# A change to a kernel

A Trainium2 kernel in raw Bass. Each change is traced through the code before it is run; then its result is given, and at the end why.

## The inputs

From the reference program:

~~~python
D_MODEL = 2048
BATCH = 1
SEQ = 256
DEPTH = 1
HEAD_DIM = 64
MIX_WIDTH = D_MODEL
SWA_WIDTH = 3 * MIX_WIDTH // 8
SWA_HEADS = SWA_WIDTH // HEAD_DIM
SWA_KV_HEADS = SWA_HEADS // 3
SWA_GROUP = SWA_HEADS // SWA_KV_HEADS
WINDOW = 128
SWA_BLOCK = 128
REL_BUCKETS = 32
REL_MAX_DIST = 128
GLA_WIDTH = 3 * MIX_WIDTH // 8
GLA_HEADS = 4
GLA_DV = GLA_WIDTH // GLA_HEADS
GLA_DK = GLA_DV // 2
GLA_LOWRANK = 16
GLA_CHUNK = 64
GATE_NORMALIZER = 16.0
GATE_LOG_MIN = -1.0
SB_WIDTH = MIX_WIDTH - SWA_WIDTH - GLA_WIDTH
SB_HEADS = SB_WIDTH // HEAD_DIM
SB_BLOCK = 128
D_FF = 4 * D_MODEL
RMS_EPS = 1e-6
NEG_INF = -1e30
PROJ_SIZES = (
    SWA_WIDTH, SWA_KV_HEADS * HEAD_DIM, SWA_KV_HEADS * HEAD_DIM,
    GLA_HEADS * GLA_DK, GLA_HEADS * GLA_DK, GLA_WIDTH, GLA_WIDTH, GLA_LOWRANK,
    SB_WIDTH, SB_WIDTH, SB_WIDTH,
)
PROJ_WIDTH = sum(PROJ_SIZES)
HEAD_DIM_2 = 128
N_Q_HEADS = 8
N_KV_HEADS = 2
GQA_GROUP = N_Q_HEADS // N_KV_HEADS
ATTN_WIDTH = N_Q_HEADS * HEAD_DIM_2
def setup_inputs(seed=0):
    out = dict(first_inputs(seed))
    for name, value in second_inputs(seed + 1).items():
        if name != "x":
            out[name + "_2"] = value
    return out
def setup_inputs(seed=0):
    import zlib
    import numpy as np
    out = dict(_drawn_inputs(seed))
    spreads = {}
    factors = {'swa_sinks': 4.109,
     'gla_gate_b': 4.218,
     'gla_norm': 3.739,
     'sb_out_norm': 2.838,
     'rel_bias_table_2': 8.0,
     'b_ada_2': 2.762,
     'pre_norm_g_2': 8.0,
     'post_norm_g_2': 8.0,
     'attn_sink_2': 8.0,
     'pool_scale_2': 8.0,
     'b_merge_2': 39.248,
     'swa_out_norm': 2.961}
    for name, (base, spread) in spreads.items():
        noise = np.random.default_rng([zlib.crc32(name.encode()), seed]).standard_normal(out[name].shape)
        drawn = base * np.exp(spread * noise) if base else spread * noise
        out[name] = __import__('jax').numpy.asarray(drawn.astype(out[name].dtype))
    for name, factor in factors.items():
        out[name] = (out[name] * factor).astype(out[name].dtype)
    return out
~~~

## The kernel

This version passes the check below. Parts that the changes do not touch are left out, as marked.

~~~python
import math
from contextlib import ExitStack
import numpy as np
import concourse.bass as bass
from concourse import mybir
from concourse.alu_op_type import AluOpType as ALU
P = 128
D_MODEL = 2048
TOK = 256
NT = TOK // P
KC = D_MODEL // P
NW = 512
D_FF = 4 * D_MODEL
EPS = 1e-6
NEG = -1e30
HD = 64
SWA_HEADS, SWA_KV, SWA_GROUP, SWA_W = 12, 4, 3, 768
GLA_HEADS, GLA_DK, GLA_DV, GLA_RANK, GLA_CHUNK = 4, 96, 192, 16, 64
SB_HEADS, SB_W = 8, 512
Q_HEADS2, KV_HEADS2, HD2 = 8, 2, 128
POOL_SIZES = (2, 4, 8, 16)
PGW = 256
BUCKETS = 32
WINDOW = 128
TAB = 512
BUCKET_ROWS = BUCKETS + 1
RAW, SPLIT, AHEAD = 8, 4, 3
SUB = 2
WARM_UP = (2, 3, 4)
ADA_W = 3 * D_MODEL // 4
V_MIX, V_MLP, V_PRE, V_GAIN, V_C, V_POOL, V_FIN, V_MER, V_COLS = 0, 16, 32, 48, 64, 80, 88, 104, 136
C_ID, C_TRI, C_REV, C_SUFFIX, C_STRICT, C_NEG, C_ONES, C_CHUNK = range(8)
def constants():
    a, b = np.arange(P)[:, None], np.arange(P)[None, :]
    same = (a // GLA_CHUNK) == (b // GLA_CHUNK)
    chunk = np.zeros((P, P))
    chunk[:, 0], chunk[:, 1] = np.arange(P) < GLA_CHUNK, np.arange(P) >= GLA_CHUNK
    mats = [a == b, (a <= b) & same, (a > b) & same, a >= b, a < b,
            np.where(a < b, 0.0, NEG), np.ones((P, P)), chunk]
    mats = np.stack([np.asarray(m, np.float32) for m in mats], 1)
    def buckets(n, exact, span):
        f = np.float32
        ratio = np.log(np.maximum(n, 1).astype(f) / f(exact)).astype(f) / f(math.log(WINDOW / exact))
        large = exact + (ratio * f(span - exact)).astype(np.int32)
        return np.where(n < exact, n, np.minimum(large, span - 1))
    dist = np.arange(TAB) - (TOK - 1)
    one = np.zeros((2, BUCKET_ROWS, TAB), np.float32)
    causal = np.where((dist >= 0) & (dist < WINDOW), buckets(np.maximum(dist, 0), BUCKETS // 2, BUCKETS), BUCKETS)
    half = BUCKETS // 2
    both = np.where(-dist > 0, half, 0) + buckets(np.abs(dist), half // 2, half)
    both = np.where(np.abs(dist) <= WINDOW, both, BUCKETS)
    one[0, causal, np.arange(TAB)] = 1.0
    one[1, both, np.arange(TAB)] = 1.0
    one = np.ascontiguousarray(one.transpose(1, 0, 2))
    pool = np.zeros((TOK, len(POOL_SIZES), TOK), np.float32)
    for g, w in enumerate(POOL_SIZES):
        for t in range(TOK):
            lo, hi = max(t - w // 2, 0), min(t + w // 2, TOK)
            pool[lo:hi, g, t] = np.float32(1.0) / np.float32(hi - lo)
            pool[t, g, t] -= 1.0
    return mats, one, pool
SWA_END = SWA_W + 2 * SWA_KV * HD
BLR_AT = SWA_END + 2 * GLA_HEADS * GLA_DK + 2 * GLA_HEADS * GLA_DV
SB_AT = BLR_AT + GLA_RANK
TAIL_AT = SWA_END + 4 * NW
ALL = tuple(range(KC // SUB))
IN_COLS = [(0, NW), (NW, NW), (2 * NW, SWA_END - 2 * NW),
# ... lines 68 to 72 left out
def straight_subs():
    def block(w, col, n, pairs, lhs, bank, first=True, last=True, turned=0):
        return [(w, P * SUB * p, col, n, lhs, SUB * p, bank, first and k == 0, last and k == len(pairs) - 1, turned)
                for k, p in enumerate(pairs)]
    first = []
    for b, (col, n) in enumerate(IN_COLS):
        first += block("w_in", col, n, ALL, "X", b % 2)
    swa_sb, gla = (0, 1, 2, 6, 7), (3, 4, 5)
    first += block("w_out", 0, NW, swa_sb, "X", 1, last=False)
    first += block("w_out", NW, NW, swa_sb, "X", 0, last=False)
    first += block("w_out", 0, NW, gla, "X", 1, first=False)
    first += block("w_out", NW, NW, gla, "X", 0, first=False)
    first += block("w_out", 2 * NW, NW, ALL, "X", 1)
    first += block("w_out", 3 * NW, NW, ALL, "X", 0)
    third = []
    for b, (col, n) in enumerate(IN2_COLS):
        third += block("w_in_2", col, n, ALL, "Y", (b + 1) % 2, turned=IN2_TURNED[b])
    fifth = []
    for n in range(4):
        fifth += block("w_out_2", n * NW, NW, ALL, "M", n % 2)
    return {"P1": first, "P3": third, "P5": fifth}
STRAIGHT = straight_subs()
QUARTERS = 4
MLP_SUBS, MERGE_SUBS = 8 * len(ALL), 3 * len(ALL)
PHASE = {}
_at = 0
for _name, _n, _turns in (("P1", len(STRAIGHT["P1"]), None), ("P2", MLP_SUBS, QUARTERS),
# ... lines 100 to 103 left out
SUBS = _at
OUT_AT = 8 * len(IN_COLS)
STAGES = []
def stage(phase, slot, name, P=0, A=0, D=0, G=0):
    STAGES.append((phase, slot, name, dict(P=P, A=A, D=D, G=G)))
# ... lines 109 to 119 left out
for _g, _s in enumerate((24, 30, 36)):
# ... lines 121 to 170 left out
for _n, _s in enumerate((100, 103, 111, 119)):
    stage("P1", _s, f"out{_n}", D=2)
    stage("P1", min(_s + 2, 119), f"res_T{_n}", P=2, A=2, D=2)
    stage("P1", min(_s + 2, 119), f"out_sq{_n}", A=2)
    if _n == 1:
        stage("P1", _s + 3, "ada_zero", G=1)
for _j in range(4):
    stage("P2", 8 * _j + 7, f"up{_j}", A=1, D=1)
    stage("P2", 8 * _j + 8, f"hid{_j}", A=1, D=1)
stage("P2", 34, "mlp_rms", D=3)
for _n in range(4):
    stage("P2", 39 + 8 * _n, f"down{_n}", A=4, D=4)
stage("P2", 63, "ada_sum", P=1)
stage("P2", 63, "ada_put", A=1)
stage("P3", -1, "mod", P=1, D=1)
stage("P3", -1, "fin_stat", D=3, G=1)
stage("P3", -1, "h2_T0", P=4, A=4, D=12)
stage("P3", 0, "h2_scale", D=4)
for _k in range(4):
    stage("P3", 2 + _k, f"h2_T{_k + 1}", P=1, A=1, D=2)
stage("P3", 7, "inb0", A=1)
stage("P3", 8, "gate_row", D=1)
stage("P3", 10, "x_fin0", D=1)
stage("P3", 12, "x_fin1", D=1)
stage("P3", 15, "inb1", A=1)
for _g, _s in enumerate((17, 24, 31, 38)):
# ... lines 197 to 219 left out
for _n in range(4):
# ... lines 221 to 225 left out
    for phase, (_, _, turns) in PHASE.items():
# ... lines 227 to 238 left out
BASE, TURN, BY_SLOT = counts()
assert [s[:2] for s in STAGES] == sorted([s[:2] for s in STAGES]), "stages in the order of their slots"
def step(e, name, k, turn=None):
    phase, before_, steps = BASE[name]
    assert 0 <= k <= steps[e], (e, name, k)
    n = before_[e] + k
    return n if turn is None else turn * TURN[phase][e] + n
def done(e, name, turn=None):
    return step(e, name, BASE[name][2][e], turn)
def program(nc, t, out):
    f32, f32r = mybir.dt.float32, mybir.dt.float32r
    ACT = mybir.ActivationFunctionType
    AX = mybir.AxisListType
    ctx = ExitStack()
    with ctx:
        def sem(name):
            return ctx.enter_context(nc.semaphore(name))
        KB = 1024
        base = (nc.sbuf_base + 31) // 32 * 32
        room = nc.sbuf_usable_end - base
        ctx.enter_context(nc.sbuf_tensor("fence", [P, room // 4 - 16], f32))
        def put(name, at, shape, dt=f32):
            size = (4 * int(np.prod(shape[1:])) + 31) // 32 * 32
            assert at + size <= room - 64, (name, at, size, room)
            return nc.alloc_sbuf_tensor_at(name, shape, dt, offset=base + at), at + size
        raw, at = put("raw", 0, [P, RAW, SUB, NW])
        w_hi, at = put("w_hi", at, [P, SPLIT, SUB, NW], f32r)
        w_lo, at = put("w_lo", at, [P, SPLIT, SUB, NW], f32r)
        x, at = put("x_res", at, [P, NT, D_MODEL])
        X_AT = at
        x_hi, at = put("X_hi", at, [P, KC, TOK], f32r)
        x_lo, at = put("X_lo", at, [P, KC, TOK], f32r)
        mats, at = put("mats", at, [P, 8, P])
        vecs, at = put("vecs_sb", at, [P, V_COLS])
        stat, at = put("stat", at, [P, 96])
        small, at = put("small", at, [P, 96])
        half, at = put("minus_half", at, [P, 8])
        cs, at = put("c_silu", at, [P, KC])
        ada_v, at = put("ada_v", at, [P, 2, KC])
        pre_g, at = put("pre_gain", at, [P, KC])
        sinks, at = put("sinks", at, [P, SWA_HEADS + Q_HEADS2])
        nsinks, at = put("nsinks", at, [P, SWA_HEADS + Q_HEADS2])
        AR = at
        Y_AT = (room - 64 - 32 * KB) // 32 * 32
        y_hi, _ = put("Y_hi", Y_AT, [P, KC, TOK], f32r)
        y_lo, _ = put("Y_lo", Y_AT + 16 * KB, [P, KC, TOK], f32r)
        swa, at = put("swa", AR, [P, NT, SWA_END])
        sbp, at = put("sbp", at, [P, NT, 3 * SB_W])
        gla, at = put("gla", at, [P, NT, SB_AT - SWA_END])
        M1_AT = at
        bias1, at = put("bias1", M1_AT, [P, SWA_HEADS, TOK])
        HT_AT = at
        heads_T, at = put("heads_T", HT_AT, [HD, 16, TOK])
        PR_AT = at
        probs, at = put("probs", PR_AT, [P, 1536])
        probs_T, at = put("probs_T", at, [P, 1536])
        soft, at = put("soft", at, [P, 1536])
        assert at <= room - 64, (at, room)
        onehot, _ = put("onehot_sb", PR_AT, [BUCKET_ROWS, 2, TAB])
        rel, _ = put("rel_sb", PR_AT + 4 * KB, [BUCKET_ROWS, SWA_HEADS + Q_HEADS2])
        tab, _ = put("tab_sb", PR_AT + 8 * KB, [SWA_HEADS, 2, TAB])
        GW = GLA_HEADS * GLA_DK
        GV = GLA_HEADS * GLA_DV
        lg, at = put("log_gate", M1_AT, [P, NT, GW])
        e_dec, at = put("e_dec", at, [P, NT, GW])
        e_inv, at = put("e_inv", at, [P, NT, GW])
        e_end, at = put("e_end", at, [P, NT, GW])
        assert at <= HT_AT
        qd_T, at = put("qd_T", HT_AT, [GLA_DK, NT, GLA_HEADS, P])
        ki_T, at = put("ki_T", at, [GLA_DK, NT, GLA_HEADS, P])
        sc_T, at = put("sc_T", at, [P, NT, GLA_HEADS, P])
        blr_T, at = put("blr_T", at, [GLA_RANK + 1, TOK])
        gw, at = put("gw_sb", at, [GLA_RANK + 1, GW])
        dec, at = put("decay", at, [GLA_DK, GLA_HEADS, 2 * NT])
        assert at <= PR_AT
        state, at = put("state", PR_AT, [GLA_DK, 3, GLA_HEADS, GLA_DV])
        k_inv, at = put("k_inv", PR_AT + 9 * KB, [P, NT, GW])
        ada_w, at = put("ada_w", AR, [P, 2, ADA_W])
        hid, at = put("hid", at, [P, NT, NW])
        x_nf, at = put("x_nf", at, [P, NT, NW])
        norm_f, at = put("norm_f", at, [P, D_MODEL])
        mod, _ = put("mod_rows", at, [2 * KC, P])
        acc, at = put("ada_acc", at + 6 * KB, [P, QUARTERS * ADA_W])
        row, at = put("gate_row", at - 4 * D_MODEL, [P, D_MODEL])
        assert at <= Y_AT, (at, Y_AT)
        y_n, _ = put("y_n", X_AT, [P, NT, D_MODEL])
        tmp_T, _ = put("tmp_T", X_AT + 16 * KB, [P, 4, NW])
# ... lines 326 to 332 left out
        ya, at = put("ya", AR, [P, Q_HEADS2, TOK])
        v2, at = put("v2", at, [P, NT, KV_HEADS2 * P])
        probs2_T, at = put("probs2_T", AR + 12 * KB, [P, 4, 2, P])
        ga, at = put("ga", at, [P, 8, TOK])
        yp, _ = put("yp", at, [P, 8, TOK])
        u, at = put("u", at, [P, NT, 1024])
        post, _ = put("post_gain", at, [P, D_MODEL])
        gp, at = put("gp", at, [P, 8, TOK])
        pool_m, at = put("pool_m", at, [P, NT, 4, TOK])
        sig, _ = put("sig", AR, [P, 2, 4, TOK])
        m_hi, at = put("M_hi", AR + 16 * KB, [P, KC, TOK], f32r)
        m_lo, at = put("M_lo", at, [P, KC, TOK], f32r)
        o_sb, _ = put("o_sb", AR, [P, NT, D_MODEL])
        sq, _ = put("sq", X_AT, [P, NT, NW])
        G = ctx.enter_context(nc.psum_tensor("G", [P, 2, NT, NW], f32))
        S = ctx.enter_context(nc.psum_tensor("S", [P, 4, NW], f32))
        mod_row = nc.dram_tensor("mod_scratch", (2 * D_MODEL,), f32, kind="Internal").ap()
        scratch = nc.dram_tensor("bias_scratch", (SWA_HEADS + Q_HEADS2, TAB), f32, kind="Internal").ap()
        ident = mats[:, C_ID, :]
        OPER = {"X": (x_hi, x_lo), "Y": (y_hi, y_lo), "M": (m_hi, m_lo)}
# ... lines 353 to 356 left out
        pe_side, act_side, dve_side, pool_side = (sem(n) for n in ("pe_side", "act_side", "dve_side", "pool_side"))
        SIDE = dict(P=pe_side, A=act_side, D=dve_side, G=pool_side)
        x_in = [sem(f"x_in{k}") for k in range(4)]
        ident_in, vecs_in, mod_out, mod_in = (sem(n) for n in ("ident_in", "vecs_in", "mod_out", "mod_in"))
        const_in, gate_w_in, table_in, tab_out, bias1_in, bias2_in = (sem(n) for n in (
            "const_in", "gate_w_in", "table_in", "tab_out", "bias1_in", "bias2_in"))
        bada_in, norm_f_in, post_in, pool_in, grp_in = (sem(n) for n in (
            "bada_in", "norm_f_in", "post_in", "pool_in", "grp_in"))
        ada_in = [sem(f"ada_in{k}") for k in range(2)]
        ada_free = sem("ada_free")
        c_ready, setup = sem("c_ready"), sem("setup")
        out_done = sem("out_done")
        zeros_ready = sem("zeros_ready")
        def enter(eng, name, turn=None):
            phase, before_, _ = BASE[name]
            for e in "PADG":
                if before_[e]:
                    n = before_[e]
                    eng.wait_ge(SIDE[e], n if turn is None else turn * TURN[phase][e] + n)
# ... lines 376 to 394 left out
        def count(s, loop, k=0):
            return s + k if loop is None else loop[0] * loop[1] + s + k
        def x_chunks(name):
            k = int(name[-1])
            return list(range(4 * k, 4 * k + 4))
        def mix_chunks(name):
            return {"0": [0, 1, 2, 3, 4, 5, 12, 13], "1": [14, 15], "2": list(range(6, 12))}[name[-1]]
        def last_chunks(name):
            k = int(name[-1])
            return list(range(8)) if k == 0 else [2 * k + 6, 2 * k + 7]
        def chunked(tile):
            return tile[:, :, :].rearrange("p a (c q) -> p (a c) q", q=TOK)
        block = ctx.enter_context(nc.Block())
        def width(s):
            a0, n0, _ = PHASE["P1"]
            return STRAIGHT["P1"][s][3] if s < a0 + n0 else NW
        @block.sync
        def _(sp):
            def load(s, loop, w, row0, col, n):
                if s >= RAW:
                    sp.wait_ge(lo_ready, count(s, loop, 1 - RAW))
                k = s % RAW
                sp.dma_start(raw[:, k, :, 0:n], w[row0:row0 + P * SUB, col].rearrange("(c p) n -> p c n", p=P)
                             ).then_inc(raw_in[k], 16)
            def load_dyn(s, loop, w, row0, col):
                sp.wait_ge(lo_ready, count(s, loop, 1 - RAW))
                k = s % RAW
                sp.dma_start(raw[:, k, :, :], w[row0, col].rearrange("(c p) n -> p c n", p=P)
                             ).then_inc(raw_in[k], 16)
            def load_x(k):
                sp.dma_start(x[:, :, NW * k:NW * (k + 1)], t["x"][:, NW * k:NW * (k + 1)]
                             .rearrange("(t p) n -> p t n", p=P)).then_inc(x_in[k], 16)
            def straight(phase):
                at0 = PHASE[phase][0]
                for s, (w, row0, col, n, *_r) in enumerate(STRAIGHT[phase]):
                    if phase == "P1" and s in (1, 3, 5):
                        load_x((s + 1) // 2)
                    load(at0 + s, None, t[w], row0, slice(col, col + n), n)
            sp.dma_start(mats[:, C_ID, :], t["mats"][:, C_ID, :]).then_inc(ident_in, 16)
            load_x(0)
            sp.dma_start(vecs[:, :], t["vecs"]).then_inc(vecs_in, 16)
            straight("P1")
            at0, n, turns = PHASE["P2"]
            with sp.Fori(0, turns) as i:
                for s in range(n):
# ... lines 440 to 443 left out
                    else:
                        load_dyn(at0 + s, (i, n), t["w_mlp_out"], bass.ds(i * D_MODEL + P * SUB * p, P * SUB),
                                 slice(NW * (b - 4), NW * (b - 3)))
                    if s % 4 == 3:
                        v = s // 4
                        sp.wait_ge(ada_free, i * 32 + 2 * v + 2)
                        sp.dma_start(ada_w[:, v % 2, :], t["w_ada_2"][P * v:P * (v + 1), bass.ds(i * ADA_W, ADA_W)]).then_inc(ada_in[v % 2], 16)
            straight("P3")
            at0, n, turns = PHASE["P4"]
# ... lines 453 to 460 left out
            for k in range(8):
                sp.wait_ge(dve_side, step("D", "fin", k + 1))
                tt, c = k % 2, slice(NW * (k // 2), NW * (k // 2 + 1))
                sp.dma_start(out[P * tt:P * (tt + 1), c], o_sb[:, tt, c]).then_inc(out_done, 16)
            sp.wait_ge(out_done, 128)
        @block.tensor
        def _(pe):
            def swap(out_, in_):
                return nc.tensor.transpose(out_, in_, ident)
# ... lines 470 to 499 left out
            def warm_up(n):
                for _ in range(n):
                    nc.tensor.matmul(S[:, 3, :], soft[:, 0:P], soft[:, 0:NW], start=True, stop=True)
            waits = {}
            def need(phase, s, e, value):
                waits.setdefault((phase, s), []).append((SIDE[e], value))
# ... lines 506 to 577 left out
            def turn_chunks(name, src, chunks, i=None, gain=None):
                enter(pe, name.replace("res_T", "out"), i)
                for k in range(len(chunks) // 2):
                    if name.startswith("res_T"):
                        pe.wait_ge(dve_side, step("D", name.replace("res_T", "out"), k + 1))
                    if k >= 4:
                        pe.wait_ge(act_side, step("A", name, k - 3, i))
                        pe.wait_ge(dve_side, step("D", name, k - 3, i))
                    if name == "h2_T0":
                        pe.wait_ge(dve_side, step("D", name, k + 1))
                    for c in range(2):
                        f = src(chunks[2 * k + c])
                        for tt in range(NT):
                            ins = swap(S[:, k % 4, TOK * c + P * tt:TOK * c + P * (tt + 1)], f(tt))
                    ins.then_inc(pe_side, 1)
            def cols(tile, at=0):
                return lambda c: (lambda tt: tile[:, tt, P * (c - at):P * (c - at + 1)])
            def stages(name, i):
                if not BASE[name][2]["P"]:
                    return
                if name.startswith("x_T"):
                    pe.wait_ge(ident_in, 16)
                    pe.wait_ge(x_in[int(name[-1])], 16)
                    turn_chunks(name, cols(x), x_chunks(name))
# ... lines 602 to 611 left out
                if name.startswith("h2_T"):
                    return turn_chunks(name, cols(y_n), last_chunks(name))
                if name == "mod":
                    pe.wait_ge(mod_in, 16)
                    pe.wait_ge(dve_side, step("D", "down2", 2, QUARTERS - 1))
                    nc.tensor.transpose(G[:, 1, 0, 0:2 * KC], mod[:, :], mats[0:2 * KC, C_ID, 0:2 * KC]).then_inc(pe_side, 1)
                    for _ in range(WARM_UP[2]):
                        nc.tensor.matmul(G[:, 1, 1, :], mats[:, C_ONES, :], norm_f[:, 0:NW], start=True, stop=True)
                    return
                enter(pe, "up0" if name == "ada_sum" else name, i)
                if name == "bias_tab":
                    pe.wait_ge(table_in, 48)
                    nc.tensor.matmul(S[0:SWA_HEADS, 0, :], rel[:, 0:SWA_HEADS], onehot[:, 0, :], start=True, stop=True)
                    nc.tensor.matmul(S[0:Q_HEADS2, 1, :], rel[:, SWA_HEADS:], onehot[:, 1, :],
                                     start=True, stop=True).then_inc(pe_side, 1)
                elif name[:5] in ("swa_T", "sb_T0", "sb_T1"):
                    src, h0 = (swa, 8 * int(name[-1])) if name[0:3] == "swa" else (sbp, 8 * int(name[-1]))
# ... lines 629 to 748 left out
                                ins = nc.tensor.matmul(S[r, b_, c_], qd_T[:, tt, h, r], state[:, n - 1, h, :],
                                                       start=False, stop=True, skip_group_check=True)
                    ins.then_inc(pe_side, 1)
                elif name == "ada_sum":
                    pe.wait_ge(ada_free, i * 32 + 4 + 32)
                    for k in range(3):
                        a = i * ADA_W + NW * k
                        ins = nc.tensor.matmul(S[:, k, :], mats[:, C_ONES, :], acc[:, bass.ds(a, NW)],
                                               start=True, stop=True)
                    ins.then_inc(pe_side, 1)
                elif name[:5] == "win_L":
                    g = int(name[-1])
                    tt, h0 = g % 2, 4 * (g // 2)
# ... lines 762 to 800 left out
        def _(act):
            def main(s, loop, slot, *_r):
                k = s % RAW
                n = width(s)
                v = 16 * (s // RAW + 1)
                act.wait_ge(raw_in[k], v if loop is None else loop[0] * (16 * loop[1] // RAW) + v)
                if s >= SPLIT:
                    act.wait_ge(used, count(s, loop, 1 - SPLIT))
                nc.scalar.activation(w_hi[:, s % SPLIT, :, 0:n], raw[:, k, :, 0:n], ACT.Copy).then_inc(hi_ready, 1)
            def halves(name, dst, chunks, i=None, gain=None):
                enter(act, name, i)
                if name == "x_T0":
                    act.wait_ge(vecs_in, 16)
                for k in range(len(chunks) // 2):
                    act.wait_ge(pe_side, step("P", name, k + 1, i))
                    c = chunks[2 * k]
                    if name in ("mix_T0", "mix_T1"):
                        act.wait_ge(used, OUT_AT - len(ALL) + c // SUB + 1)
                    src = S[:, k % 4, :].rearrange("p (c q) -> p c q", c=2)
                    if gain is None:
                        nc.scalar.activation(dst[:, c:c + 2, :], src, ACT.Copy).then_inc(act_side, 1)
                    else:
                        for d in range(2):
                            ins = nc.scalar.activation(dst[:, c + d, :], src[:, d, :], ACT.Copy,
                                                       scale=vecs[:, gain + c + d:gain + c + d + 1])
                        ins.then_inc(act_side, 1)
            def mean_square(name, tile, n, col):
                flat = S[:, :, :].rearrange("p a b -> p (a b)")
                for tt in range(NT):
                    if tt:
                        act.wait_ge(act_side, step("A", name, tt))
                    nc.scalar.activation(flat[:, 0:n], tile(tt), ACT.Square, scale=n ** -0.5,
                                         accum_out=stat[:, col + tt:col + tt + 1]).then_inc(act_side, 1)
            def stages(name, i):
# ... lines 835 to 964 left out
                elif name[:2] == "up":
                    b = int(name[2:])
                    act.wait_ge(used, count(PHASE["P2"][0], (i, MLP_SUBS), 8 * (b + 1)))
                    nc.scalar.activation(hid[:, :, :], G[:, (b + 1) % 2, :, :], ACT.Relu).then_inc(act_side, 1)
                elif name[:3] == "hid":
                    b = int(name[3:])
                    nc.scalar.activation(x_hi[:, 4 * b:4 * b + 4, :], chunked(hid), ACT.Copy).then_inc(act_side, 1)
                elif name == "ada_put":
                    act.wait_ge(pe_side, done("P", "ada_sum", i))
                    nc.scalar.activation(acc[:, bass.ds(i * ADA_W, ADA_W)], S[:, 0:3, :].rearrange("p a b -> p (a b)"),
                                         ACT.Copy).then_inc(act_side, 1)
                elif name[:4] == "down":
                    n = int(name[4:])
                    for k in range(4):
# ... lines 979 to 1035 left out
        def _(dve):
            def main(s, loop, slot, phase=None, i=None, local=None):
                k, n = s % RAW, width(s)
                dve.wait_ge(hi_ready, count(s, loop, 1))
                nc.vector.tensor_tensor(w_lo[:, s % SPLIT, :, 0:n], raw[:, k, :, 0:n], w_hi[:, s % SPLIT, :, 0:n],
                                        ALU.subtract).then_inc(lo_ready, 1)
                if phase == "P2" and local % 2 == 0:
                    v, hf = local // 4, (local // 2) % 2
                    if local == 0:
                        dve.wait_ge(bada_in, 16)
                    if hf == 0:
                        dve.wait_ge(ada_in[v % 2], i * 128 + 16 * (v // 2 + 1))
                    dve.wait_ge(ada_free, i * 32 + 2 * v + hf + 3)
                    wide_ = ADA_W // 2
                    a = acc[:, bass.ds(i * ADA_W + wide_ * hf, wide_)]
                    nc.vector.scalar_tensor_tensor(a, ada_w[:, v % 2, wide_ * hf:wide_ * (hf + 1)], cs[:, v:v + 1], a,
                                                   ALU.mult, ALU.add).then_inc(ada_free, 1)
            def halves(name, hi, lo, chunks, i=None, gain=None):
                enter(dve, name, i)
                if name == "x_T0":
                    dve.wait_ge(vecs_in, 16)
                for k in range(len(chunks) // 2):
                    dve.wait_ge(act_side, step("A", name, k + 1, i))
                    c = chunks[2 * k]
                    src = S[:, k % 4, :].rearrange("p (c q) -> p c q", c=2)
                    if gain is None:
                        nc.vector.tensor_tensor(lo[:, c:c + 2, :], src, hi[:, c:c + 2, :],
                                                ALU.subtract).then_inc(dve_side, 1)
                    else:
                        for d in range(2):
                            ins = nc.vector.scalar_tensor_tensor(
                                lo[:, c + d, :], src[:, d, :], vecs[:, gain + c + d:gain + c + d + 1],
                                hi[:, c + d, :], ALU.mult, ALU.subtract)
                        ins.then_inc(dve_side, 1)
            def rms_sum():
                nc.vector.tensor_reduce(stat[:, 56:58], stat[:, 48:56].rearrange("p (t n) -> p t n", t=2), axis=AX.X,
                                        op=ALU.add).then_inc(dve_side, 1)
                dve.wait_ge(dve_side, step("D", "o3", 1))
                nc.vector.tensor_scalar(stat[:, 58:60], stat[:, 56:58], EPS, None, ALU.add).then_inc(dve_side, 1)
            def wide(ap, n):
                return ap.unsqueeze(2).broadcast_to([ap.shape[0], ap.shape[1], n])
# ... lines 1077 to 1087 left out
            def softmax_sum(name, nh):
                first_step = 1 if name[:5] == "win_M" else 2
                nc.vector.tensor_tensor(small[:, 60:60 + nh], small[:, 36:36 + nh], small[:, 48:48 + nh],
                                        ALU.add).then_inc(dve_side, 1)
                dve.wait_ge(dve_side, step("D", name, first_step))
                nc.vector.reciprocal(small[:, 72:72 + nh], small[:, 60:60 + nh]).then_inc(dve_side, 1)
            def stages(name, i):
# ... lines 1095 to 1247 left out
                elif name == "mlp_rms":
                    nc.vector.tensor_reduce(stat[:, 40:42], stat[:, 32:40].rearrange("p (t n) -> p t n", t=2), axis=AX.X,
                                            op=ALU.add).then_inc(dve_side, 1)
                    dve.wait_ge(dve_side, step("D", name, 1, i))
                    nc.vector.tensor_scalar(stat[:, 42:44], stat[:, 40:42], EPS, None, ALU.add).then_inc(dve_side, 1)
                    dve.wait_ge(dve_side, step("D", name, 2, i))
                    nc.vector.reciprocal(stat[:, 44:46], stat[:, 42:44]).then_inc(dve_side, 1)
                elif name[:4] == "down":
                    n = int(name[4:])
                    dve.wait_ge(used, count(PHASE["P2"][0], (i, MLP_SUBS), 8 * (n + 5)))
                    c = slice(NW * n, NW * (n + 1))
                    for tt in range(NT):
                        nc.vector.scalar_tensor_tensor(x[:, tt, c], G[:, (n + 1) % 2, tt, :], stat[:, 44 + tt:45 + tt],
                                                       x[:, tt, c], ALU.mult, ALU.add).then_inc(dve_side, 1)
                    if n == 0:
                        dve.wait_ge(norm_f_in, 16)
                    for tt in range(NT):
                        dve.wait_ge(dve_side, step("D", name, 1 + tt, i))
                        nc.vector.tensor_tensor(x_nf[:, tt, :], x[:, tt, c], norm_f[:, c], ALU.mult).then_inc(dve_side, 1)
                elif name == "fin_stat":
                    nc.vector.tensor_reduce(stat[:, 80:84], stat[:, 64:80].rearrange("p (t n) -> p t n", t=4), axis=AX.X,
                                            op=ALU.add).then_inc(dve_side, 1)
                    dve.wait_ge(dve_side, step("D", name, 1))
                    nc.vector.tensor_scalar(stat[:, 84:86], stat[:, 80:82], EPS, None, ALU.add).then_inc(dve_side, 1)
                    dve.wait_ge(dve_side, step("D", name, 2))
                    nc.vector.scalar_tensor_tensor(stat[:, 86:88], stat[:, 84:86], EPS, stat[:, 82:84],
                                                   ALU.mult, ALU.add).then_inc(dve_side, 1)
                elif name[:5] == "x_fin":
                    tt = int(name[-1])
                    nc.vector.scalar_tensor_tensor(x[:, tt, :], x[:, tt, :], stat[:, 84 + tt:85 + tt], norm_f[:, :],
                                                   ALU.mult, ALU.mult).then_inc(dve_side, 1)
                elif name == "vectors":
                    dve.wait_ge(const_in, 48)
                    nc.vector.tensor_scalar(nsinks[:, :], sinks[:, :], -1.0, None, ALU.mult)
                    nc.vector.tensor_tensor(pre_g[:, :], vecs[:, V_PRE:V_PRE + KC], vecs[:, V_FIN:V_FIN + KC],
                                            ALU.mult).then_inc(dve_side, 1)
                elif name == "gate_row":
                    dve.wait_ge(post_in, 16)
                    nc.vector.tensor_tensor(row[:, :], acc[:, 2 * D_MODEL:], post[:, :], ALU.mult).then_inc(dve_side, 1)
                elif name[:5] == "win_L":
                    g = int(name[-1])
                    dve.wait_ge(pe_side, done("P", name))
# ... lines 1290 to 1332 left out
                elif name == "br_p":
# ... lines 1334 to 1336 left out
                    dve.wait_ge(dve_side, step("D", name, 1, i))
                    nc.vector.tensor_tensor(sig[:, 0, :, :], sig[:, 0, :, :], sig[:, 1, :, :], ALU.add).then_inc(dve_side, 1)
                    dve.wait_ge(act_side, done("A", name, i))
                    nc.vector.tensor_tensor(m_lo[:, bass.ds(i * 4, 4), :], sig[:, 0, :, :], m_hi[:, bass.ds(i * 4, 4), :],
                                            ALU.subtract).then_inc(dve_side, 1)
                elif name[0] == "o":
                    n = int(name[1:])
                    dve.wait_ge(used, PHASE["P5"][0] + 8 * (n + 1))
                    c = slice(NW * n, NW * (n + 1))
                    for tt in range(NT):
                        dve.wait_ge(act_side, step("A", name, tt + 1))
                        if n == 3 and tt == 1:
# ... lines 1349 to 1351 left out
                elif name == "fin":
                    dve.wait_ge(pool_side, done("G", name))
                    for n in range(4):
                        c = slice(NW * n, NW * (n + 1))
                        for tt in range(NT):
                            nc.vector.scalar_tensor_tensor(o_sb[:, tt, c], o_sb[:, tt, c], stat[:, 58 + tt:59 + tt],
                                                           x[:, tt, c], ALU.mult, ALU.add).then_inc(dve_side, 1)
                else:
                    raise AssertionError(name)
# ... lines 1361 to 1363 left out
        def _(pool):
            def one_over_rms(name, src, dst, n, k0=0):
                nc.gpsimd.tensor_scalar(stat[:, dst:dst + n], stat[:, src:src + n], EPS, None, ALU.add).then_inc(pool_side, 1)
                pool.wait_ge(pool_side, step("G", name, k0 + 1))
                nc.gpsimd.tensor_tensor(stat[:, dst:dst + n], stat[:, dst:dst + n], half[:, 0:n], ALU.pow).then_inc(pool_side, 1)
            def load(dst, src, arrived):
                pool.dma_start(dst, src).then_inc(arrived, 16)
            def skewed(at_, heads):
                ap = scratch[:, :]
                return bass.AP(tensor=ap.tensor, offset=at_, ap=[[1, P], [TAB, heads], [1, TOK]])
# ... lines 1374 to 1388 left out
            enter(pool, "x_stat")
            pool.wait_ge(act_side, done("A", "x_stat"))
            one_over_rms("x_stat", 0, 2, 2)
            enter(pool, "gla_ones")
            nc.gpsimd.memset(blr_T[:, :], 1.0).then_inc(pool_side, 1)
            load(gw[0:GLA_RANK, :], t["gla_gate_w"], gate_w_in)
            load(gw[GLA_RANK:GLA_RANK + 1, :], t["gla_gate_b"], gate_w_in)
            enter(pool, "sb_N")
            pool.wait_ge(act_side, done("A", "sb_N"))
            one_over_rms("sb_N", 8, 10, 2)
            enter(pool, "swa_N")
            pool.wait_ge(act_side, done("A", "swa_N"))
            one_over_rms("swa_N", 4, 6, 2)
            enter(pool, "gla_O")
            pool.wait_ge(act_side, done("A", "gla_O"))
            one_over_rms("gla_O", 16, 24, 8)
            enter(pool, "ada_zero")
            nc.gpsimd.memset(acc[:, 0:D_MODEL], 0.0).then_inc(ada_free, 4)
            nc.gpsimd.memset(acc[:, D_MODEL:], 0.0).then_inc(pool_side, 1)
            pool.wait_ge(pool_side, done("G", "ada_zero"))
            pool.wait_ge(ada_free, 4)
            load(acc[0:1, :], t["b_ada_2"], bada_in)
            load(norm_f[:, :], t["norm_final"].partition_broadcast(P), norm_f_in)
            pool.wait_ge(act_side, done("A", "ada_put", QUARTERS - 2))
            load(mod_row[:], acc[0:1, 0:2 * D_MODEL], mod_out)
            pool.wait_ge(mod_out, 16)
            load(mod[:, :], mod_row.rearrange("(c p) -> c p", p=P), mod_in)
            pool.wait_ge(dve_side, done("D", "fin_stat"))
            nc.gpsimd.tensor_tensor(stat[:, 84:88], stat[:, 84:88], half[:, 0:4], ALU.pow).then_inc(pool_side, 1)
            load(post[:, :], t["post_norm_g_2"].partition_broadcast(P), post_in)
            enter(pool, "inb0")
            for tt in range(NT):
                load(bias2[:, tt, :, :], skewed(SWA_HEADS * TAB + P * tt, Q_HEADS2), bias2_in)
            load(pool_m[:, :, :, :], t["pool_m"].rearrange("(t p) g n -> p t g n", p=P), pool_in)
            enter(pool, "pool_1")
            load(w_grp[:, :, :, :], t["w_pool_group_2"].rearrange("g (c p) n -> p g c n", p=P), grp_in)
            pool.wait_ge(dve_side, step("D", "o3", 2))
            nc.gpsimd.tensor_tensor(stat[:, 58:60], stat[:, 58:60], half[:, 0:2], ALU.pow).then_inc(pool_side, 1)
WEIGHTS = ("w_in", "w_out", "w_mlp_in", "w_mlp_out", "w_ada_2", "w_in_2", "w_merge_2", "w_branch_attn_2",
           "w_branch_pool_2", "w_out_2", "w_pool_group_2", "gla_gate_w")
def kernel(**inputs):
# ... lines 1430 to 1432 left out
    def by_feature(v):
        return v.reshape(-1, P).T
    gains = np.concatenate([a["swa_out_norm"][0]] + [a["gla_norm"][0]] * GLA_HEADS + [a["sb_out_norm"][0]])
    mats, onehot, pool_m = constants()
# ... lines 1437 to 1446 left out
    t = {k: nc.dram_tensor(f"in_{k}", v.shape, mybir.dt.from_np(v.dtype), kind="ExternalInput").ap()
         for k, v in arrays.items()}
    out = nc.dram_tensor("out", (TOK, D_MODEL), mybir.dt.float32, kind="ExternalOutput").ap()
# ... lines 1450 to 1453 left out
~~~

## The check

Each version is built for the chip and then run in the instruction-level simulator with its race detector on. The run must end, and the outputs must be finite and agree with the reference within bounds. A version can fail by a data race, a semaphore race, a deadlock, NaN or inf, wrong values, a read of memory that it has not written, or a refusal by the build. The simulator fills memory that was never written with NaN and refuses most reads of bytes that still belong to an earlier tile. The race detector takes semaphore waits and drains, with what follows from them, as order. Queue order serves between TensorE's matmuls and transposes, except in the row-tile case below; on another engine it does not order a compute instruction's write after an earlier compute instruction's read, whatever the distance. It also counts as data races, when nothing orders them, two engines on one PSUM bank and 32-partition quadrant, reads included; two matmuls from different row tiles of one tiling mode into one bank and quadrant; and two Pool instructions in which different Q7 cores both read or both write the same 16 partitions, the cores being counted from each operand's start partition. A wait on an engine's compute instruction covers its earlier compute instructions. Most reads of SBUF or PSUM bytes last written under another tensor's name are refused, padding included.

## Change 1, to the kernel above

~~~diff
--- before.py
+++ after.py
@@ -28,6 +28,9 @@
 SUB = 2
 WARM_UP = (2, 3, 4)
 ADA_W = 3 * D_MODEL // 4
+GRP = 32
+FOLD = slice(32, 32 + GRP)
+ADA_ROWS = 3 * D_MODEL // P
 V_MIX, V_MLP, V_PRE, V_GAIN, V_C, V_POOL, V_FIN, V_MER, V_COLS = 0, 16, 32, 48, 64, 80, 88, 104, 136
 C_ID, C_TRI, C_REV, C_SUFFIX, C_STRICT, C_NEG, C_ONES, C_CHUNK = range(8)
 def constants():
@@ -35,6 +38,7 @@
     same = (a // GLA_CHUNK) == (b // GLA_CHUNK)
     chunk = np.zeros((P, P))
     chunk[:, 0], chunk[:, 1] = np.arange(P) < GLA_CHUNK, np.arange(P) >= GLA_CHUNK
+    chunk[:, FOLD] = np.arange(P)[:, None] % GRP == np.arange(GRP)[None, :]
     mats = [a == b, (a <= b) & same, (a > b) & same, a >= b, a < b,
             np.where(a < b, 0.0, NEG), np.ones((P, P)), chunk]
     mats = np.stack([np.asarray(m, np.float32) for m in mats], 1)
@@ -93,6 +97,9 @@
     return {"P1": first, "P3": third, "P5": fifth}
 STRAIGHT = straight_subs()
 QUARTERS = 4
+ADA_OPS = [0, 2, 4, 6, 7, 9, 11, 13, 14, 16, 18, 20, 21, 23, 25, 27, 28, 30, 32, 34, 35, 37, 39, 41, 42, 44, 46, 48,
+           49, 51, 53, 55]
+ADA_LOADS = [5 + 7 * _v // 2 for _v in range(16)]
 MLP_SUBS, MERGE_SUBS = 8 * len(ALL), 3 * len(ALL)
 PHASE = {}
 _at = 0
@@ -172,16 +179,14 @@
     stage("P1", _s, f"out{_n}", D=2)
     stage("P1", min(_s + 2, 119), f"res_T{_n}", P=2, A=2, D=2)
     stage("P1", min(_s + 2, 119), f"out_sq{_n}", A=2)
-    if _n == 1:
-        stage("P1", _s + 3, "ada_zero", G=1)
 for _j in range(4):
     stage("P2", 8 * _j + 7, f"up{_j}", A=1, D=1)
     stage("P2", 8 * _j + 8, f"hid{_j}", A=1, D=1)
 stage("P2", 34, "mlp_rms", D=3)
 for _n in range(4):
+    if _n == 3:
+        stage("P2", 58, "ada_fold", D=2)
     stage("P2", 39 + 8 * _n, f"down{_n}", A=4, D=4)
-stage("P2", 63, "ada_sum", P=1)
-stage("P2", 63, "ada_put", A=1)
 stage("P3", -1, "mod", P=1, D=1)
 stage("P3", -1, "fin_stat", D=3, G=1)
 stage("P3", -1, "h2_T0", P=4, A=4, D=12)
@@ -189,7 +194,8 @@
 for _k in range(4):
     stage("P3", 2 + _k, f"h2_T{_k + 1}", P=1, A=1, D=2)
 stage("P3", 7, "inb0", A=1)
-stage("P3", 8, "gate_row", D=1)
+stage("P3", 8, "gate_sum", P=1, D=1)
+stage("P3", 9, "gate_row", P=1, D=1)
 stage("P3", 10, "x_fin0", D=1)
 stage("P3", 12, "x_fin1", D=1)
 stage("P3", 15, "inb1", A=1)
@@ -317,9 +323,15 @@
         hid, at = put("hid", at, [P, NT, NW])
         x_nf, at = put("x_nf", at, [P, NT, NW])
         norm_f, at = put("norm_f", at, [P, D_MODEL])
-        mod, _ = put("mod_rows", at, [2 * KC, P])
-        acc, at = put("ada_acc", at + 6 * KB, [P, QUARTERS * ADA_W])
-        row, at = put("gate_row", at - 4 * D_MODEL, [P, D_MODEL])
+        acc, at = put("ada_acc", at, [P, ADA_W])
+        acc_T, at = put("ada_acc_T", at, [P, ADA_W])
+        at = max(at, AR + 48 * KB)
+        ada_sum, at = put("ada_sum", at, [P, QUARTERS * ADA_W // GRP])
+        gate_T, _ = put("gate_T", at, [KC, P])
+        b_ada, at = put("b_ada", at, [ADA_ROWS, P])
+        post, at = put("post_gain", at, [KC, P])
+        gate_v, at = put("gate_v", at, [P, KC])
+        row, at = put("gate_row", at, [P, D_MODEL])
         assert at <= Y_AT, (at, Y_AT)
         y_n, _ = put("y_n", X_AT, [P, NT, D_MODEL])
         tmp_T, _ = put("tmp_T", X_AT + 16 * KB, [P, 4, NW])
@@ -336,7 +348,6 @@
         ga, at = put("ga", at, [P, 8, TOK])
         yp, _ = put("yp", at, [P, 8, TOK])
         u, at = put("u", at, [P, NT, 1024])
-        post, _ = put("post_gain", at, [P, D_MODEL])
         gp, at = put("gp", at, [P, 8, TOK])
         pool_m, at = put("pool_m", at, [P, NT, 4, TOK])
         sig, _ = put("sig", AR, [P, 2, 4, TOK])
@@ -346,7 +357,7 @@
         sq, _ = put("sq", X_AT, [P, NT, NW])
         G = ctx.enter_context(nc.psum_tensor("G", [P, 2, NT, NW], f32))
         S = ctx.enter_context(nc.psum_tensor("S", [P, 4, NW], f32))
-        mod_row = nc.dram_tensor("mod_scratch", (2 * D_MODEL,), f32, kind="Internal").ap()
+        gate_row = nc.dram_tensor("gate_scratch", (KC, P), f32, kind="Internal").ap()
         scratch = nc.dram_tensor("bias_scratch", (SWA_HEADS + Q_HEADS2, TAB), f32, kind="Internal").ap()
         ident = mats[:, C_ID, :]
         OPER = {"X": (x_hi, x_lo), "Y": (y_hi, y_lo), "M": (m_hi, m_lo)}
@@ -357,11 +368,11 @@
         pe_side, act_side, dve_side, pool_side = (sem(n) for n in ("pe_side", "act_side", "dve_side", "pool_side"))
         SIDE = dict(P=pe_side, A=act_side, D=dve_side, G=pool_side)
         x_in = [sem(f"x_in{k}") for k in range(4)]
-        ident_in, vecs_in, mod_out, mod_in = (sem(n) for n in ("ident_in", "vecs_in", "mod_out", "mod_in"))
+        ident_in, vecs_in, gate_out, gate_in = (sem(n) for n in ("ident_in", "vecs_in", "gate_out", "gate_in"))
         const_in, gate_w_in, table_in, tab_out, bias1_in, bias2_in = (sem(n) for n in (
             "const_in", "gate_w_in", "table_in", "tab_out", "bias1_in", "bias2_in"))
-        bada_in, norm_f_in, post_in, pool_in, grp_in = (sem(n) for n in (
-            "bada_in", "norm_f_in", "post_in", "pool_in", "grp_in"))
+        b_ada_in, norm_f_in, post_in, pool_in, grp_in = (sem(n) for n in (
+            "b_ada_in", "norm_f_in", "post_in", "pool_in", "grp_in"))
         ada_in = [sem(f"ada_in{k}") for k in range(2)]
         ada_free = sem("ada_free")
         c_ready, setup = sem("c_ready"), sem("setup")
@@ -444,9 +455,9 @@
                     else:
                         load_dyn(at0 + s, (i, n), t["w_mlp_out"], bass.ds(i * D_MODEL + P * SUB * p, P * SUB),
                                  slice(NW * (b - 4), NW * (b - 3)))
-                    if s % 4 == 3:
-                        v = s // 4
-                        sp.wait_ge(ada_free, i * 32 + 2 * v + 2)
+                    if s in ADA_LOADS:
+                        v = ADA_LOADS.index(s)
+                        sp.wait_ge(ada_free, i * 32 + 2 * v + 1)
                         sp.dma_start(ada_w[:, v % 2, :], t["w_ada_2"][P * v:P * (v + 1), bass.ds(i * ADA_W, ADA_W)]).then_inc(ada_in[v % 2], 16)
             straight("P3")
             at0, n, turns = PHASE["P4"]
@@ -590,6 +601,14 @@
                         for tt in range(NT):
                             ins = swap(S[:, k % 4, TOK * c + P * tt:TOK * c + P * (tt + 1)], f(tt))
                     ins.then_inc(pe_side, 1)
+            def fold(out_, c0, n):
+                nc.tensor.matmul(out_, b_ada[:, :], mats[0:ADA_ROWS, C_ID, c0:c0 + n], start=True, stop=False,
+                                 skip_group_check=True)
+                sums = ada_sum[:, 4 * c0:4 * (c0 + n)].rearrange("p (c q) -> p q c", q=P // GRP)
+                for q in range(P // GRP):
+                    ins = nc.tensor.matmul(out_[GRP * q:GRP * (q + 1), :], mats[:, C_CHUNK, FOLD], sums[:, q, :],
+                                           start=False, stop=True, skip_group_check=True)
+                ins.then_inc(pe_side, 1)
             def cols(tile, at=0):
                 return lambda c: (lambda tt: tile[:, tt, P * (c - at):P * (c - at + 1)])
             def stages(name, i):
@@ -612,13 +631,14 @@
                 if name.startswith("h2_T"):
                     return turn_chunks(name, cols(y_n), last_chunks(name))
                 if name == "mod":
-                    pe.wait_ge(mod_in, 16)
+                    pe.wait_ge(b_ada_in, 16)
+                    pe.wait_ge(const_in, 48)
                     pe.wait_ge(dve_side, step("D", "down2", 2, QUARTERS - 1))
-                    nc.tensor.transpose(G[:, 1, 0, 0:2 * KC], mod[:, :], mats[0:2 * KC, C_ID, 0:2 * KC]).then_inc(pe_side, 1)
+                    fold(G[:, 1, 0, 0:2 * KC], 0, 2 * KC)
                     for _ in range(WARM_UP[2]):
                         nc.tensor.matmul(G[:, 1, 1, :], mats[:, C_ONES, :], norm_f[:, 0:NW], start=True, stop=True)
                     return
-                enter(pe, "up0" if name == "ada_sum" else name, i)
+                enter(pe, name, i)
                 if name == "bias_tab":
                     pe.wait_ge(table_in, 48)
                     nc.tensor.matmul(S[0:SWA_HEADS, 0, :], rel[:, 0:SWA_HEADS], onehot[:, 0, :], start=True, stop=True)
@@ -749,13 +769,10 @@
                                 ins = nc.tensor.matmul(S[r, b_, c_], qd_T[:, tt, h, r], state[:, n - 1, h, :],
                                                        start=False, stop=True, skip_group_check=True)
                     ins.then_inc(pe_side, 1)
-                elif name == "ada_sum":
-                    pe.wait_ge(ada_free, i * 32 + 4 + 32)
-                    for k in range(3):
-                        a = i * ADA_W + NW * k
-                        ins = nc.tensor.matmul(S[:, k, :], mats[:, C_ONES, :], acc[:, bass.ds(a, NW)],
-                                               start=True, stop=True)
-                    ins.then_inc(pe_side, 1)
+                elif name == "gate_sum":
+                    fold(S[:, 0, 0:KC], 2 * KC, KC)
+                elif name == "gate_row":
+                    swap(S[0:KC, 1, 0:P], gate_v[:, :]).then_inc(pe_side, 1)
                 elif name[:5] == "win_L":
                     g = int(name[-1])
                     tt, h0 = g % 2, 4 * (g // 2)
@@ -969,10 +986,6 @@
                 elif name[:3] == "hid":
                     b = int(name[3:])
                     nc.scalar.activation(x_hi[:, 4 * b:4 * b + 4, :], chunked(hid), ACT.Copy).then_inc(act_side, 1)
-                elif name == "ada_put":
-                    act.wait_ge(pe_side, done("P", "ada_sum", i))
-                    nc.scalar.activation(acc[:, bass.ds(i * ADA_W, ADA_W)], S[:, 0:3, :].rearrange("p a b -> p (a b)"),
-                                         ACT.Copy).then_inc(act_side, 1)
                 elif name[:4] == "down":
                     n = int(name[4:])
                     for k in range(4):
@@ -1039,17 +1052,17 @@
                 dve.wait_ge(hi_ready, count(s, loop, 1))
                 nc.vector.tensor_tensor(w_lo[:, s % SPLIT, :, 0:n], raw[:, k, :, 0:n], w_hi[:, s % SPLIT, :, 0:n],
                                         ALU.subtract).then_inc(lo_ready, 1)
-                if phase == "P2" and local % 2 == 0:
-                    v, hf = local // 4, (local // 2) % 2
-                    if local == 0:
-                        dve.wait_ge(bada_in, 16)
+                if phase == "P2" and local in ADA_OPS:
+                    v, hf = ADA_OPS.index(local) // 2, ADA_OPS.index(local) % 2
                     if hf == 0:
                         dve.wait_ge(ada_in[v % 2], i * 128 + 16 * (v // 2 + 1))
-                    dve.wait_ge(ada_free, i * 32 + 2 * v + hf + 3)
                     wide_ = ADA_W // 2
-                    a = acc[:, bass.ds(i * ADA_W + wide_ * hf, wide_)]
-                    nc.vector.scalar_tensor_tensor(a, ada_w[:, v % 2, wide_ * hf:wide_ * (hf + 1)], cs[:, v:v + 1], a,
-                                                   ALU.mult, ALU.add).then_inc(ada_free, 1)
+                    a, w = acc[:, wide_ * hf:wide_ * (hf + 1)], ada_w[:, v % 2, wide_ * hf:wide_ * (hf + 1)]
+                    if v == 0:
+                        nc.vector.tensor_scalar(a, w, cs[:, 0:1], None, ALU.mult).then_inc(ada_free, 1)
+                    else:
+                        dve.wait_ge(ada_free, i * 32 + 2 * v + hf + 2)
+                        nc.vector.scalar_tensor_tensor(a, w, cs[:, v:v + 1], a, ALU.mult, ALU.add).then_inc(ada_free, 1)
             def halves(name, hi, lo, chunks, i=None, gain=None):
                 enter(dve, name, i)
                 if name == "x_T0":
@@ -1252,6 +1265,13 @@
                     nc.vector.tensor_scalar(stat[:, 42:44], stat[:, 40:42], EPS, None, ALU.add).then_inc(dve_side, 1)
                     dve.wait_ge(dve_side, step("D", name, 2, i))
                     nc.vector.reciprocal(stat[:, 44:46], stat[:, 42:44]).then_inc(dve_side, 1)
+                elif name == "ada_fold":
+                    dve.wait_ge(ada_free, i * 32 + 3 + 32)
+                    nc.vector.transpose(acc_T[:, :], acc[:, :]).then_inc(dve_side, 1)
+                    dve.wait_ge(dve_side, step("D", name, 1, i))
+                    n = ADA_W // GRP
+                    nc.vector.tensor_reduce(ada_sum[:, bass.ds(i * n, n)], acc_T[:, :].rearrange("p (b k) -> p b k", k=GRP),
+                                            axis=AX.X, op=ALU.add).then_inc(dve_side, 1)
                 elif name[:4] == "down":
                     n = int(name[4:])
                     dve.wait_ge(used, count(PHASE["P2"][0], (i, MLP_SUBS), 8 * (n + 5)))
@@ -1281,9 +1301,13 @@
                     nc.vector.tensor_scalar(nsinks[:, :], sinks[:, :], -1.0, None, ALU.mult)
                     nc.vector.tensor_tensor(pre_g[:, :], vecs[:, V_PRE:V_PRE + KC], vecs[:, V_FIN:V_FIN + KC],
                                             ALU.mult).then_inc(dve_side, 1)
+                elif name == "gate_sum":
+                    dve.wait_ge(pe_side, done("P", name))
+                    nc.vector.tensor_copy(gate_v[:, :], S[:, 0, 0:KC]).then_inc(dve_side, 1)
                 elif name == "gate_row":
+                    dve.wait_ge(pe_side, done("P", name))
                     dve.wait_ge(post_in, 16)
-                    nc.vector.tensor_tensor(row[:, :], acc[:, 2 * D_MODEL:], post[:, :], ALU.mult).then_inc(dve_side, 1)
+                    nc.vector.tensor_tensor(gate_T[:, :], S[0:KC, 1, 0:P], post[:, :], ALU.mult).then_inc(dve_side, 1)
                 elif name[:5] == "win_L":
                     g = int(name[-1])
                     dve.wait_ge(pe_side, done("P", name))
@@ -1342,6 +1366,8 @@
                 elif name[0] == "o":
                     n = int(name[1:])
                     dve.wait_ge(used, PHASE["P5"][0] + 8 * (n + 1))
+                    if n == 0:
+                        dve.wait_ge(gate_in, 16)
                     c = slice(NW * n, NW * (n + 1))
                     for tt in range(NT):
                         dve.wait_ge(act_side, step("A", name, tt + 1))
@@ -1402,24 +1428,21 @@
             enter(pool, "gla_O")
             pool.wait_ge(act_side, done("A", "gla_O"))
             one_over_rms("gla_O", 16, 24, 8)
-            enter(pool, "ada_zero")
-            nc.gpsimd.memset(acc[:, 0:D_MODEL], 0.0).then_inc(ada_free, 4)
-            nc.gpsimd.memset(acc[:, D_MODEL:], 0.0).then_inc(pool_side, 1)
-            pool.wait_ge(pool_side, done("G", "ada_zero"))
-            pool.wait_ge(ada_free, 4)
-            load(acc[0:1, :], t["b_ada_2"], bada_in)
+            enter(pool, "out1")
+            pool.sem_inc(ada_free, 3)
+            load(b_ada[:, :], t["b_ada_2"].rearrange("a (c p) -> (a c) p", p=P), b_ada_in)
+            load(post[:, :], t["post_norm_g_2"].rearrange("(c p) -> c p", p=P), post_in)
             load(norm_f[:, :], t["norm_final"].partition_broadcast(P), norm_f_in)
-            pool.wait_ge(act_side, done("A", "ada_put", QUARTERS - 2))
-            load(mod_row[:], acc[0:1, 0:2 * D_MODEL], mod_out)
-            pool.wait_ge(mod_out, 16)
-            load(mod[:, :], mod_row.rearrange("(c p) -> c p", p=P), mod_in)
             pool.wait_ge(dve_side, done("D", "fin_stat"))
             nc.gpsimd.tensor_tensor(stat[:, 84:88], stat[:, 84:88], half[:, 0:4], ALU.pow).then_inc(pool_side, 1)
-            load(post[:, :], t["post_norm_g_2"].partition_broadcast(P), post_in)
             enter(pool, "inb0")
             for tt in range(NT):
                 load(bias2[:, tt, :, :], skewed(SWA_HEADS * TAB + P * tt, Q_HEADS2), bias2_in)
             load(pool_m[:, :, :, :], t["pool_m"].rearrange("(t p) g n -> p t g n", p=P), pool_in)
+            pool.wait_ge(dve_side, done("D", "gate_row"))
+            load(gate_row[:, :], gate_T[:, :], gate_out)
+            pool.wait_ge(gate_out, 16)
+            load(row[:, :], gate_row.rearrange("c p -> (c p)").partition_broadcast(P), gate_in)
             enter(pool, "pool_1")
             load(w_grp[:, :, :, :], t["w_pool_group_2"].rearrange("g (c p) n -> p g c n", p=P), grp_in)
             pool.wait_ge(dve_side, step("D", "o3", 2))
~~~

### Trace

**1. The hunks.**
- Constants: `GRP`=32, `FOLD`=32:64, `ADA_ROWS`=48. Columns 32 to 63 of the chunk matrix now hold `p % 32 == j`.
- `ADA_OPS` and `ADA_LOADS` replace the `local % 2` and `s % 4` tests.
- Stages: `ada_zero`, `ada_sum` and `ada_put` go. `ada_fold` (P2, 58, D=2) and `gate_sum` (P3, 8, P=1 D=1) come, and `gate_row` moves to slot 9 with P=1.
- SBUF: `acc` shrinks to [P,1536]. `acc_T`, `ada_sum`, `gate_T`, `b_ada`, `gate_v` are new; `post` and `row` move.
- DRAM `gate_scratch` replaces `mod_scratch`. Semaphores `gate_out`, `gate_in` and `b_ada_in` replace three others.
- SP: new slots and threshold for the `ada_w` loads.
- PE: `fold` into G[:,1,0] and S bank 0, then a swap into S bank 1.
- ACT: `ada_put` goes.
- DVE: accumulation without zeroing, `ada_fold`, the gate steps, and a `gate_in` wait in `o0`.
- Pool: `sem_inc(ada_free, 3)` and reordered loads.

**2. Space.** From AR: `ada_w` 12288, `hid` 4096, `x_nf` 4096, `norm_f` 8192, `acc` 6144, `acc_T` 6144, giving 40960. `max` raises this to 49152. Then `ada_sum` 768, `b_ada` 512, `post` 512, `gate_v` 64 and `row` 8192 end at 59200. The old end was 28 KB + 6 KB + 24 KB = 59392, which passed the same assert. The new layout fits.

**3. Aliases.** `gate_T, _ = put("gate_T", at, ...)` does not advance, so `gate_T` and `b_ada` share AR+49920. The last `b_ada` read is the PE fold in `gate_sum`. DVE writes `gate_T` after `pe_side` reaches `gate_row`, a later PE instruction. `gate_T` is read under its own name.
`pool_m` spans AR+40 KB to 48 KB and is loaded at `inb0`, before `gate_sum`. `ada_sum` starts at exactly 48 KB, and `m_lo` also ends there. `gp` (32 to 40 KB) and `u` (24 to 32 KB) meet only the dead `acc` and `acc_T`, plus `norm_f` as before. Lines 326 to 332 (homes of `bias2`, `w_grp`) are left out, so overlap with them cannot be decided.

**4. Does Pool release P1 memory too early?** `enter(pool, "out1")` now stands at slot 103 instead of 106. The last stage at slot 119 gives 120 subs and `OUT_AT`=88. The gla blocks of `w_out` begin at 88+10=98, so the mix stages that fill X lie before 98, and `out1` waits for every side step counted before it. The projections, `e_inv`, `e_end` and `bias1`, old tenants of these bytes, have their readers in those steps. SP's first `ada_w` write waits on `ada_free`, raised after that enter.

**5. `ada_free` counts.** Start is 3. SP at turn 0: v=0 needs 1, v=1 needs 3, v=2 needs 5, which is both halves of v=0 done, freeing slot 0. v=15 needs 31, meaning 28 operations, through v=13. Turn 1: v=0 needs 33, 30 operations, through v=14; v=1 needs 35, all 32.
DVE: for v=1, hf=0 the wait is 4, the completion of v=0, hf=0. For v=15, hf=1 it is 33, or 30 operations, through v=14, hf=1, the producer of that half. `ada_fold` waits for 35, all 32. v=0 has no `ada_free` wait, but needs `ada_in`, whose DMA followed Pool's increment. Each `ada_in` semaphore has one DMA in flight, since v+2 waits for v's two operations.

**6. Can SP and DVE block each other?** `ADA_OPS` has 28+4=32 entries. Its first-half slots are 0, 4, 7, 11, ..., 49, 53. `ADA_LOADS` gives 5, 8, 12, 15, ..., 54, 57. SP reaches slot L once the low half of L-8 is done. For v=0 that is -3 against 0; v=1: 0 against 4; v=8: 33-8=25 against 28; v=15: 49 against 53. DVE issues the low half before its `ada_in` wait, so each load is issued in time. In the other direction, at slot 57 SP needs operation 27, at DVE slot 48, whose load v=13 went out at slot 50 and whose weights are already issued. No cycle closes.

**7. Reuse of `acc` and `acc_T`.** Does the next turn's `tensor_scalar` overwrite `acc` while the transpose reads it? Between them DVE executes `dve.wait_ge(dve_side, step("D", name, 1, i))`, the transpose's completion, so the write is ordered. The reduce's read of `acc_T` precedes `down3`, whose own step waits cover the reduce before the next turn's transpose. The same wait gives transpose-to-reduce order, which the Trainium skill's VectorE page demands of a semaphore rather than the DRAM-free pipeline flush.

**8. Correction to step 7's wording.** The flush named there is the DRAIN, which that page says does not make a read after write safe. The finding stands on the semaphore wait.

**9. Arithmetic of the fold.** The VectorE page states that the transpose works on separate 32×32 blocks: `acc_T[32a+r, 32b+k]` = `acc[32a+k, 32b+r]`. The reduce gives `ada_sum[32a+r, 48i+b]`, the sum over k. The matmul with FOLD sums over a: output partition 32q+j, column c takes block 4c+q, which is feature 128c+32q+j. That is the per-partition layout the old transpose of `mod` gave. The bias product gives `b_ada[c0+c, p]`, K=48 with a [48,n] identity slice, once per feature.
The PSUM order: `start=True` covers all four quadrants of columns 0:n and sets their bits, then each `start=False` adds in one quadrant. The rows all start at partition 0, and output starts are 0, 32, 64, 96. No second row tile of one mode appears.

**10. Does `mod` read `ada_sum` too early?** The `mod` stage's own wait on DVE is for `down2`, step 2 of turn 3, and `ada_fold` of turn 3 comes after it. `fold(..., 0, 32)` reads columns 0:128. Turns 0, 1, 2 write 0:48, 48:96, 96:144; turn 3 writes 144:192. The wait covers turn 2's fold, and turn 3's bytes are disjoint. `gate_sum` reads 128:192 after a full `enter`. `const_in` and `b_ada_in` are both awaited. G[:,1] was released by the two `down2` reads.

**11. Gate path.** `gate_sum` writes S bank 0 after all `h2_T` steps. DVE copies [P,16] after PE's increment. `enter(pe, "gate_row")` includes that copy; the swap gives [16,128] in bank 1, and DVE multiplies one PSUM and one SBUF operand. `post` is awaited. Pool waits for `gate_row`, stores, waits `gate_out`, then broadcasts into `row`; `o0` waits `gate_in`. The lines that read `row` (near 1349, perhaps in ACT's omitted part) are hidden.

**12. Operands and removed waits.** `bass.ds(i * n, n)` on a DVE output matches the form used for `m_lo`. An fp32 DVE transpose over [128,1536] has both dimensions divisible by 32; on a dtype limit the Trainium skill does not say. With P2's PE and ACT stages gone, `enter` recomputes from the tables, and no printed wait names a removed stage. Which columns of `C_CHUNK` the gla code reads is left out.

**13. Weighing.** No printed line yields a fault. The riskiest new access is PE's `ada_sum` read in `mod`; the column split of step 10, with the `down2` wait, closes it. Residual risk lies in the fp32 transpose, hidden placements and `pool.sem_inc`. The forecast is a pass.

Verdict before the run: it passes the check (chance of passing: 80 in 100).

### Result

The version passed the check. It also gave the right result on a Trainium2 chip.

## Why change 1 passed

A near version failed with a data race:

~~~text
RaceCondition: Single-core race (core 0)
READ(b_ada_97) without proper synchronization with prior op WRITE(pool_m_117) that updates pool_in to 16, but this READ only waited on pool_in >= 0. The prior op is SDMA packets on SWDGE queue 0 (qPoolDynamic) engines 0,1,2,3,4,5,6,7,8,9,10,11,12,13,14,15 (#16 on engine 0).
Prior Instruction I-12034 :  PL DMACopy out=[dt.float32@pool_m_117_set:[[2048, 128], [1024, 2], [1, 1024]]] in=[dt.float32@in_pool_m_set:[[1024, 128], [131072, 2], [1, 1024]]] queue=qPoolDynamic mode=Copy oob_is_err=True cce_op=AluOpType.bypass single_packet=False ant_dge_precooked=False  update:S[pool_in]+=16
[cut]
~~~

From that version to this one:

~~~diff
--- before.py
+++ after.py
@@ -326,11 +326,11 @@
         acc, at = put("ada_acc", at, [P, ADA_W])
         acc_T, at = put("ada_acc_T", at, [P, ADA_W])
-        at = max(at, AR + 42 * KB)
+        at = max(at, AR + 48 * KB)
         ada_sum, at = put("ada_sum", at, [P, QUARTERS * ADA_W // GRP])
+        gate_T, _ = put("gate_T", at, [KC, P])
         b_ada, at = put("b_ada", at, [ADA_ROWS, P])
         post, at = put("post_gain", at, [KC, P])
-        gate_T, at = put("gate_T", at, [KC, P])
         gate_v, at = put("gate_v", at, [P, KC])
-        row, at = put("gate_row", AR + 50 * KB, [P, D_MODEL])
+        row, at = put("gate_row", at, [P, D_MODEL])
         assert at <= Y_AT, (at, Y_AT)
         y_n, _ = put("y_n", X_AT, [P, NT, D_MODEL])
~~~

The easiest place to break is byte placement. From `AR`, `pool_m` covers bytes 40960 to 49152, and Pool loads it after `enter(pool, "inb0")`, while the `gate_sum` fold at the next slot still reads `b_ada` and `ada_sum`. No wait puts that load after the fold. Only `at = max(at, AR + 48 * KB)` protects them: `ada_sum` starts at 49152 and `b_ada` at 49920, past `pool_m`.

The near version had `at = max(at, AR + 42 * KB)`, so `ada_sum` lay at 43008 to 43776 and `b_ada` at 43776 to 44288, inside `pool_m`. `post`, `gate_T` and `gate_v` were inside too. The message reports exactly this: READ(b_ada_97) against WRITE(pool_m_117) by I-12034, having "only waited on pool_in >= 0". It does not print the reader; likely it is the bias matmul of `fold(S[:, 0, 0:KC], 2 * KC, KC)`, since the earlier `mod` fold is covered by Pool's `inb0` entry.

The deciding rule, from the check and the message, is that a DMA write and an engine's access to the same bytes need an order from semaphore waits or drains, or what follows from them. Here `pool_m`'s load and the fold's reads, on separate bytes, need none. `gate_T` may share `b_ada`'s bytes because DVE waits for PE's later `gate_row` step before writing.

The trace in hindsight. The forecast was right. Step 3 decided it: it placed `pool_m` at 40 KB to 48 KB, saw its load come before `gate_sum`, and started `ada_sum` at exactly 48 KB. Step 2's total of 59200 against 59392 recounts.

Step 7 is false in "DRAM-free pipeline flush": the flush is the DRAIN, and it does not make a read after write safe. Step 8 already put this right.

Step 12 is false in "With P2's PE and ACT stages gone": only `ada_sum` and `ada_put` went. That removes P2's last PE side step, but `up`, `hid` and `down` keep their ACT steps. The finding that no printed wait names a removed stage stands.

Step 13 named the `mod` read of `ada_sum` as riskiest; that read is sound (columns 0:128 against 144:192), but the near failure came from the placement in step 3.

Step 3 on `bias2` and `w_grp`, step 11 on the readers of `row`, and step 12 on `C_CHUNK` rested on left-out lines. The pass settles those for the simulator, along with `pool.sem_inc` and the fp32 transpose; the chip result was also right.

To carry over. When buffers that outlive a phase are moved into a shared arena, compute their byte ranges against every buffer that the next phase loads by DMA, and check that either the ranges are disjoint or the load waits for the last reader.
